# Start-up of the first FFN: one-k-tile opening visits with their own weight packing, earlier weight prefetch, a new split-product order, and accumulator copies shared between two engines

A Trainium2 kernel in Tile, reviewed for correctness before it was run.

## The reference

~~~python
import math
import numpy as np
import jax, jax.numpy as jnp
from jax import lax
D_MODEL = 2048
BATCH = 1
SEQ = 256
DEPTH = 1
N_SUB = 3
DIFF_HEADS = 8
DIFF_QK_DIM = 64
DIFF_V_DIM = 2 * DIFF_QK_DIM
DN_HEADS = 8
DN_K_DIM = 128
DN_V_DIM = 128
DN_CONV = 4
DN_CHUNK = 64
DT_MIN = 1e-3
DT_MAX = 1e-1
D_FF = ((8 * D_MODEL // 3 + 255) // 256) * 256
REL_BUCKETS = 32
REL_MAX_DIST = 128
Q_BLOCK = 128
DEEPNORM_ALPHA = (2 * DEPTH) ** 0.25
DEEPNORM_BETA = (8 * DEPTH) ** -0.25
LN_EPS = 1e-5
RMS_EPS = 1e-6
IN_SIZES = (DIFF_HEADS * 2 * DIFF_QK_DIM, DIFF_HEADS * 2 * DIFF_QK_DIM, DIFF_HEADS * DIFF_V_DIM,
            DN_HEADS * DN_K_DIM, DN_HEADS * DN_K_DIM, DN_HEADS * DN_V_DIM, DN_HEADS * DN_V_DIM,
            DN_HEADS, DN_HEADS, D_MODEL, D_MODEL)
D_IN = sum(IN_SIZES)
kernel_name = 'hybrid_diffattn_gdn_macaron_deepnorm_adaln'
def layer_norm(x, g, b):
    xf = x.astype(jnp.float32)
    mu = xf.mean(-1, keepdims=True)
    var = jnp.square(xf - mu).mean(-1, keepdims=True)
    return ((xf - mu) * lax.rsqrt(var + LN_EPS) * g.astype(jnp.float32) + b.astype(jnp.float32)).astype(x.dtype)
def rms_norm(x, w, eps):
    xf = x.astype(jnp.float32)
    return (xf * lax.rsqrt(jnp.mean(xf * xf, -1, keepdims=True) + eps) * w.astype(jnp.float32)).astype(x.dtype)
def l2_normalize(x):
    return x * lax.rsqrt(jnp.sum(x * x, -1, keepdims=True) + RMS_EPS)
def split_cols(t, sizes):
    return jnp.split(t, np.cumsum(sizes)[:-1].tolist(), axis=-1)
def swiglu_ffn(h, w_in, w_out):
    g, u = jnp.split(h @ w_in, 2, axis=-1)
    return (jax.nn.silu(g) * u) @ w_out
def t5_bucket(rel):
    n = jnp.maximum(rel, 0)
    max_exact = REL_BUCKETS // 2
    nf = jnp.maximum(n, max_exact).astype(jnp.float32)
    large = max_exact + (jnp.log(nf / max_exact) / math.log(REL_MAX_DIST / max_exact)
                         * (REL_BUCKETS - max_exact)).astype(jnp.int32)
    large = jnp.minimum(large, REL_BUCKETS - 1)
    return jnp.where(n < max_exact, n, large)
def diff_attention(q, k, v, lam, rel_bias):
    B, S, H, _, dk = q.shape
    nblk = S // Q_BLOCK
    qb = q.reshape(B, nblk, Q_BLOCK, H, 2, dk).swapaxes(0, 1)
    kpos = jnp.arange(S, dtype=jnp.int32)
    scale = DIFF_QK_DIM ** -0.5
    def block(args):
        qi, bi = args
        qpos = bi * Q_BLOCK + jnp.arange(Q_BLOCK, dtype=jnp.int32)
        rel = qpos[:, None] - kpos[None, :]
        bias = rel_bias[t5_bucket(rel)].astype(jnp.float32).transpose(2, 0, 1)
        s = jnp.einsum('bqhmd,bkhmd->bhmqk', qi, k).astype(jnp.float32) * scale
        s = s + bias[None, :, None]
        s = jnp.where(rel >= 0, s, -jnp.inf)
        p = jax.nn.softmax(s, axis=-1)
        p = p[:, :, 0] - lam * p[:, :, 1]
        return jnp.einsum('bhqk,bkhd->bqhd', p.astype(v.dtype), v)
    o = lax.map(block, (qb, jnp.arange(nblk, dtype=jnp.int32)))
    return o.swapaxes(0, 1).reshape(B, S, H, v.shape[-1])
def gated_delta_rule(q, k, v, g, beta):
    B, S, H, dk = q.shape
    dv = v.shape[-1]
    C = DN_CHUNK
    N = S // C
    c5 = lambda t: t.reshape(B, N, C, H, t.shape[-1]).transpose(1, 0, 3, 2, 4)
    c4 = lambda t: t.reshape(B, N, C, H).transpose(1, 0, 3, 2)
    qc, kc, vc = c5(q), c5(k), c5(v)
    gc, bc = c4(g), c4(beta)
    G = jnp.cumsum(gc, axis=-1)
    tril = jnp.tril(jnp.ones((C, C), bool))
    strict = jnp.tril(jnp.ones((C, C), bool), -1)
    gdiff = G[..., :, None] - G[..., None, :]
    decay = jnp.where(tril, jnp.exp(jnp.where(tril, gdiff, 0.0)), 0.0)
    kb = kc * bc[..., None]
    A = jnp.where(strict, jnp.einsum('nbhid,nbhjd->nbhij', kb, kc) * decay, 0.0)
    eye = jnp.eye(C, dtype=jnp.float32)
    T = lax.linalg.triangular_solve(A + eye, jnp.broadcast_to(eye, A.shape), left_side=True,
                                    lower=True, unit_diagonal=True)
    u = T @ (vc * bc[..., None])
    w = T @ (kb * jnp.exp(G)[..., None])
    qk = jnp.where(tril, jnp.einsum('nbhid,nbhjd->nbhij', qc, kc) * decay, 0.0)
    q_dec = qc * jnp.exp(G)[..., None]
    k_dec = kc * jnp.exp(G[..., -1:] - G)[..., None]
    g_last = jnp.exp(G[..., -1])
    def step(state, inp):
        u_c, w_c, qd_c, kd_c, qk_c, gl_c = inp
        v_new = u_c - w_c @ state
        o = qd_c @ state + qk_c @ v_new
        state = state * gl_c[..., None, None] + jnp.einsum('bhcd,bhce->bhde', kd_c, v_new)
        return state, o
    s0 = jnp.zeros((B, H, dk, dv), jnp.float32)
    _, o = lax.scan(step, s0, (u, w, q_dec, k_dec, qk, g_last))
    return o.transpose(1, 0, 3, 2, 4).reshape(B, S, H, dv)
def hybrid_mixer(h, w_in, conv_w, a_log, dt_bias, dn_norm_w, lam_params, subln_w, rel_bias,
                 w_a, w_b, w_o, lam_init):
    B, S, _ = h.shape
    dq, dk_, dv_, nq, nk, nv, nz, nb, na, ga, gb = split_cols(h @ w_in, IN_SIZES)
    lp = lam_params.astype(jnp.float32)
    lam = jnp.exp(jnp.sum(lp[0] * lp[1])) - jnp.exp(jnp.sum(lp[2] * lp[3])) + lam_init
    ya = diff_attention(dq.reshape(B, S, DIFF_HEADS, 2, DIFF_QK_DIM),
                        dk_.reshape(B, S, DIFF_HEADS, 2, DIFF_QK_DIM),
                        dv_.reshape(B, S, DIFF_HEADS, DIFF_V_DIM), lam, rel_bias)
    ya = rms_norm(ya, subln_w, LN_EPS) * (1.0 - lam_init)
    ya = ya.reshape(B, S, DIFF_HEADS * DIFF_V_DIM) @ w_a
    qkv = jnp.concatenate([nq, nk, nv], axis=-1)
    ch = qkv.shape[-1]
    qkv = lax.conv_general_dilated(qkv, conv_w[:, None, :], window_strides=(1,),
                                   padding=((DN_CONV - 1, 0),),
                                   dimension_numbers=('NWC', 'WIO', 'NWC'), feature_group_count=ch)
    qkv = jax.nn.silu(qkv).astype(jnp.float32)
    cq, ck, cv = split_cols(qkv, (DN_HEADS * DN_K_DIM, DN_HEADS * DN_K_DIM, DN_HEADS * DN_V_DIM))
    q = l2_normalize(cq.reshape(B, S, DN_HEADS, DN_K_DIM)) * (DN_K_DIM ** -0.5)
    k = l2_normalize(ck.reshape(B, S, DN_HEADS, DN_K_DIM))
    v = cv.reshape(B, S, DN_HEADS, DN_V_DIM)
    beta = jax.nn.sigmoid(nb.astype(jnp.float32))
    g = -jnp.exp(a_log.astype(jnp.float32)) * jax.nn.softplus(na.astype(jnp.float32) + dt_bias.astype(jnp.float32))
    o = gated_delta_rule(q, k, v, g, beta)
    o = rms_norm(o, dn_norm_w, RMS_EPS) * jax.nn.silu(nz.reshape(B, S, DN_HEADS, DN_V_DIM).astype(jnp.float32))
    yb = o.reshape(B, S, DN_HEADS * DN_V_DIM).astype(h.dtype) @ w_b
    merged = jax.nn.sigmoid(ga) * ya + jax.nn.sigmoid(gb) * yb
    return merged @ w_o
def setup_inputs(seed: int = 0) -> dict:
    key = jax.random.key(seed)
    ks = jax.random.split(key, 20)
    f32 = jnp.float32
    nrm = lambda kk, shape, s: jax.random.normal(kk, shape, f32) * s
    diff_v_w = DIFF_HEADS * DIFF_V_DIM
    dn_v_w = DN_HEADS * DN_V_DIM
    conv_ch = 2 * DN_HEADS * DN_K_DIM + dn_v_w
    dt = jnp.exp(jax.random.uniform(ks[11], (DEPTH, DN_HEADS), f32, math.log(DT_MIN), math.log(DT_MAX)))
    return {
        'x': nrm(ks[0], (BATCH, SEQ, D_MODEL), 1.0),
        'c': nrm(ks[1], (BATCH, D_MODEL), 1.0),
        'w_ada': nrm(ks[2], (DEPTH, D_MODEL, N_SUB * 3 * D_MODEL), 0.5 * D_MODEL ** -0.5),
        'b_ada': nrm(ks[3], (DEPTH, N_SUB * 3 * D_MODEL), 0.02),
        'ln_g': 1.0 + nrm(ks[4], (DEPTH, N_SUB, D_MODEL), 0.02),
        'ln_b': nrm(ks[5], (DEPTH, N_SUB, D_MODEL), 0.02),
        'w_ffn_in': nrm(ks[6], (DEPTH, 2, D_MODEL, 2 * D_FF), D_MODEL ** -0.5),
        'w_ffn_out': nrm(ks[7], (DEPTH, 2, D_FF, D_MODEL), DEEPNORM_BETA * D_FF ** -0.5),
        'w_in': nrm(ks[8], (DEPTH, D_MODEL, D_IN), D_MODEL ** -0.5),
        'conv_w': nrm(ks[9], (DEPTH, DN_CONV, conv_ch), DN_CONV ** -0.5),
        'dn_a_log': jnp.log(jax.random.uniform(ks[10], (DEPTH, DN_HEADS), f32, 1.0, 16.0)),
        'dn_dt_bias': dt + jnp.log(-jnp.expm1(-dt)),
        'dn_norm_w': 1.0 + nrm(ks[12], (DEPTH, DN_V_DIM), 0.02),
        'diff_lambda': nrm(ks[13], (DEPTH, 4, DIFF_QK_DIM), 0.1),
        'diff_subln_w': 1.0 + nrm(ks[14], (DEPTH, DIFF_V_DIM), 0.02),
        'rel_bias': nrm(ks[15], (REL_BUCKETS, DIFF_HEADS), 0.5),
        'w_branch_a': nrm(ks[16], (DEPTH, diff_v_w, D_MODEL), diff_v_w ** -0.5),
        'w_branch_b': nrm(ks[17], (DEPTH, dn_v_w, D_MODEL), dn_v_w ** -0.5),
        'w_out': nrm(ks[18], (DEPTH, D_MODEL, D_MODEL), DEEPNORM_BETA * D_MODEL ** -0.5),
    }
def reference(x, c, w_ada, b_ada, ln_g, ln_b, w_ffn_in, w_ffn_out, w_in, conv_w, dn_a_log,
              dn_dt_bias, dn_norm_w, diff_lambda, diff_subln_w, rel_bias, w_branch_a, w_branch_b, w_out):
    B = x.shape[0]
    for l in range(DEPTH):
        lam_init = 0.8 - 0.6 * math.exp(-0.3 * l)
        ada = (jax.nn.silu(c) @ w_ada[l] + b_ada[l]).reshape(B, N_SUB, 3, D_MODEL)
        shift, scale, gate = ada[:, :, 0, None], ada[:, :, 1, None], ada[:, :, 2, None]
        y = swiglu_ffn(x * (1.0 + scale[:, 0]) + shift[:, 0], w_ffn_in[l, 0], w_ffn_out[l, 0])
        x = layer_norm(DEEPNORM_ALPHA * x + 0.5 * gate[:, 0] * y, ln_g[l, 0], ln_b[l, 0])
        y = hybrid_mixer(x * (1.0 + scale[:, 1]) + shift[:, 1], w_in[l], conv_w[l], dn_a_log[l],
                         dn_dt_bias[l], dn_norm_w[l], diff_lambda[l], diff_subln_w[l], rel_bias,
                         w_branch_a[l], w_branch_b[l], w_out[l], lam_init)
        x = layer_norm(DEEPNORM_ALPHA * x + gate[:, 1] * y, ln_g[l, 1], ln_b[l, 1])
        y = swiglu_ffn(x * (1.0 + scale[:, 2]) + shift[:, 2], w_ffn_in[l, 1], w_ffn_out[l, 1])
        x = layer_norm(DEEPNORM_ALPHA * x + 0.5 * gate[:, 2] * y, ln_g[l, 2], ln_b[l, 2])
    return x
_drawn_inputs = setup_inputs
def setup_inputs(seed=0):
    import zlib
    import numpy as np
    out = dict(_drawn_inputs(seed))
    spreads = {}
    factors = {'b_ada': 6.099,
     'dn_a_log': 8.0,
     'dn_dt_bias': 3.017,
     'dn_norm_w': 8.0,
     'diff_lambda': 8.0,
     'diff_subln_w': 8.0,
     'rel_bias': 3.955}
    for name, (base, spread) in spreads.items():
        noise = np.random.default_rng([zlib.crc32(name.encode()), seed]).standard_normal(out[name].shape)
        drawn = base * np.exp(spread * noise) if base else spread * noise
        out[name] = __import__('jax').numpy.asarray(drawn.astype(out[name].dtype))
    for name, factor in factors.items():
        out[name] = (out[name] * factor).astype(out[name].dtype)
    return out
~~~

## The kernel before

This version passed the check below.

Parts that the change does not touch are left out, as marked.

~~~python
import math
from contextlib import ExitStack
import concourse.bass as bass
import concourse.tile as tile
from concourse import mybir
from concourse._compat import with_exitstack
F32 = mybir.dt.float32
F32R = mybir.dt.float32r
I32 = mybir.dt.int32
AF = mybir.ActivationFunctionType
ALU = mybir.AluOpType
AX = mybir.AxisListType
PSUM = bass.MemoryType.PSUM
DRAM = bass.MemoryType.DRAM
D = 2048
S = 256
DFF = 5632
KT = D // 128
NPAIR = DFF // 128
NH = 8
LN_EPS = 1e-5
RMS_EPS = 1e-6
ALPHA = 2.0 ** 0.25
LAM_INIT = 0.8 - 0.6 * math.exp(0.0)
NEG = -1.0e30
BLK = 16
LEVELS = (128 // BLK).bit_length() - 1
SIZES = {0: (28, 16), 2: (24, 20)}
VISITS = ((0, 2, 0, 7), (2, 2, 0, 7), (4, 4, 0, 7), (8, 4, 0, 3), (8, 8, 3, 7), (12, 4, 0, 3))
SRAW = 4
FIRST_LOADS = (0, 1)
DEPTH = 3
PACE = 2.5
START_LO = (1, 1, 1, 2, 0, 0)
RAWB = 6
WB = 4
MARGIN = 0.9
MIXER_JOBS = [("d", 0), ("v", 0), ("d", 1), ("a", 0), ("d", 2), ("a", 1), ("d", 3), ("a", 2), ("a", 3)]
POOL_LO = 0
TAIL = 2
LAST_TAIL = 5
MORE0 = 12
X_PACE = 8.0
MIXER_ADA = [(2, 0)]
TAIL_ADA = [(1, 2), (2, 1)]
FFN_ADA = [(0, 2), (1, 0), (1, 1)]
FFN_PACE = 4.0
GATE_PACE = 6.0
TAIL_PACE = 4.6
class _Thread:
    def __init__(self, k, gen):
        self.k, self.gen, self.ready, self.done = k, gen, k.t, False
    def step(self):
        k = self.k
# ... lines 55 to 58 left out
        except StopIteration:
            self.done = True
            k.threads.remove(self)
class _Engine:
    def __init__(self, k, eng, fixed, per):
        self.k, self.eng, self.fixed, self.per, self.t = k, eng, fixed, per, 0.0
    def __getattr__(self, name):
        f = getattr(self.eng, name)
        def call(*args, **kw):
            out = kw["out"] if "out" in kw else args[0]
# ... lines 69 to 72 left out
class _Kernel:
    def __init__(self, tc):
# ... lines 75 to 85 left out
        self.depth = RAWB
    def uid(self):
        self.n += 1
        return self.n
    def spawn(self, gen):
        th = _Thread(self, gen)
        self.threads.append(th)
        return th
    def pump(self):
        for th in sorted(self.threads, key=lambda x: x.ready):
            if not th.done and th.ready <= self.t:
                th.step()
        self.chain = self.t + 0.2
# ... lines 99 to 103 left out
    def bank(self, shape, name):
        if len(self.users) == 4:
            th = self.users.pop(0)
            if th is not None:
                self.wait(lambda: th.done)
        self.users.append(None)
        return self.psm.tile(shape, F32, tag="mm", name=f"{name}{self.uid()}")
    def read(self, gen, back=1):
        th = self.spawn(gen)
        self.users[-back] = th
        return th
    def mm3(self, ps, lhs, rhs, start, stop):
        mm = self.nc.tensor.matmul
        mm(ps, lhsT=lhs[0], rhs=rhs[0], start=start, stop=False, skip_group_check=True)
        mm(ps, lhsT=lhs[0], rhs=rhs[1], start=False, stop=False, skip_group_check=True)
        mm(ps, lhsT=lhs[1], rhs=rhs[0], start=False, stop=stop, skip_group_check=True)
        self.t += 3 * _cols(ps) * 4.22e-4
    def mm(self, ps, lhsT, rhs, start=True, stop=True):
        self.nc.tensor.matmul(ps, lhsT=lhsT, rhs=rhs, start=start, stop=stop, skip_group_check=True)
        self.t += max(0.213, _cols(ps) * 1.67e-3)
        self.chain = max(self.chain, self.t + 0.2)
    def tr(self, ps, src, ident=None):
        self.nc.tensor.transpose(ps, src, self.ident if ident is None else ident)
        self.t += 0.107
        self.chain = max(self.chain, self.t + 0.2)
# ... lines 129 to 131 left out
    def _dma(self):
        i = self.nd
        self.came[i] = self.load(self.through.get(i - RAWB, 0.0))
        raw = self.rawp.tile([128, 1024], F32, tag="raw", name=f"raw{i}")
# ... lines 136 to 138 left out
    def _split(self):
# ... lines 140 to 150 left out
        else:
            hi, lo = [self.wp.tile([128, 1024], F32R, tag=x, name=f"{x}{i}") for x in ("hi", "lo")]
        chain, self.chain = self.chain, self.came.pop(i)
        self.A.activation(hi, raw, AF.Copy)
        eng = self.P if self.pool_lo and i % self.pool_lo == 0 else self.V
        eng.tensor_tensor(lo, raw, hi.bitcast(F32), ALU.subtract)
        self.through[i] = self.chain
        self.chain = chain
        self.split[i] = (hi, lo)
        self.ns += 1
    def ahead(self, upto):
        n = len(self.plan)
        while True:
            if self.nd < min(n, self.ns + self.depth):
                self._dma()
            elif self.ns < min(n, upto + 1):
                self._split()
            else:
                break
    def hold(self, first, n):
        u = self.uid()
        bufs = [self.htp.tile([128, KT, S], F32R, tag=f"h_{x}", name=f"held_{x}{u}").rearrange("p a b -> p (a b)")
                for x in ("hi", "lo")]
        for i in range(n):
            self.held[first + i] = [b[:, i * 1024:(i + 1) * 1024] for b in bufs]
    def weights(self, held=0):
        while self.plan[self.nu][1] is not None:
            self.nu += 1
        i = self.nu
        upto, n = i, WB - 1 - held
        while n and upto + 1 < len(self.plan):
            upto += 1
            n -= self.plan[upto][1] is None and upto not in self.held
        self.ahead(upto)
        self.nu += 1
# ... lines 186 to 197 left out
def _rsqrt(k, pool, y, x, tag):
    k.V.tensor_scalar(y.bitcast(I32), x.bitcast(I32), 1, None, ALU.arith_shift_right)
    k.V.tensor_scalar(y.bitcast(I32), y.bitcast(I32), -1, 0x5F3759DF, ALU.mult, ALU.add)
    t = pool.tile(list(x.shape), F32, tag=tag, name=f"{tag}{k.uid()}")
    for _ in range(3):
        k.V.tensor_tensor(t, y, y, ALU.mult)
        k.V.scalar_tensor_tensor(t, t, -0.5, x, ALU.mult, ALU.mult)
        k.V.scalar_tensor_tensor(y, t, 1.5, y, ALU.add, ALU.mult)
def _products(k, ps, w, kt0, nkt, acts, first, last):
    nb = len(acts)
    hv, lv = [x.rearrange("p (k b m) -> p k b m", k=nkt, b=nb) for x in w]
    for j in range(nkt):
        for b in range(nb):
            acts[b].need(k, kt0 + j)
            ah, al = acts[b]
            k.mm3(ps[:, b, :], (hv[:, j, b, :], lv[:, j, b, :]),
                  (ah[:, kt0 + j, :], al[:, kt0 + j, :]),
                  start=(first and j == 0 and b == 0),
                  stop=(last and j == nkt - 1))
            k.pump()
def _wstat(k, n, acts):
    ps = k.bank([128, 2, 256], "mm")
    nkt = 8 // len(acts)
    for c in range(n):
        _products(k, ps, k.weights(), c * nkt, nkt, acts, c == 0, c == n - 1)
    return ps
def _tile(part, kt):
    return part[kt] if isinstance(part, dict) else part[:, kt, :]
def _xprod(k, ps, w, act, kt, j, t, lo, hi, last, first=0):
    act.need(k, kt)
    sl = slice(j * 512 + lo, j * 512 + hi)
    tk = slice(t * 128, (t + 1) * 128)
    k.mm3(ps[:, lo:hi], (_tile(act[0], kt)[:, tk], _tile(act[1], kt)[:, tk]), (w[0][:, sl], w[1][:, sl]),
          start=(kt == first), stop=(kt == last))
    k.pump()
def _xbanks(k, kt0, n, act, name="mx"):
    pss = [k.bank([128, 512], name) for _ in range(2)]
    for c in range(n // 2):
        w = k.weights()
        for j in range(2):
            for t in range(2):
                _xprod(k, pss[t], w, act, kt0 + 2 * c + j, j, t, 0, 512, kt0 + n - 1, kt0)
    return pss
def _xstat(k, n, act, done, tail=0):
    pss = [k.bank([128, 512], "mx") for _ in range(2)]
    halves = [(0, 512)]
    pss = [[ps] for ps in pss]
    if tail:
        halves = [(0, 256), (256, 512)]
        pss = [[pss[0][0], pss[1][0]],
               [k.pss.tile([128, 512], F32, tag="sm", name=f"mx{k.uid()}") for _ in range(2)]]
    def part(c, w, j, t, i):
        lo, hi = halves[i]
        _xprod(k, pss[t][i], w, act, 2 * c + j, j, t, lo, hi, 2 * n - 1)
    more = max(0, tail - WB)
    if more:
        k.hold(k.nu + n - tail, more)
    for c in range(n - tail):
        w = k.weights()
        for j in range(2):
            for t in range(2):
                for i in range(len(halves)):
                    part(c, w, j, t, i)
    if not tail:
        for t in range(2):
            k.read(done(t, pss[t][0], 0, 512), 2 - t)
        return
    ws = [k.weights(max(0, i - more)) for i in range(tail)]
    for t in range(2):
        for i, (lo, hi) in enumerate(halves):
            for c in range(n - tail, n):
                for j in range(2):
                    part(c, ws[c - n + tail], j, t, i)
            for _ in done(t, pss[t][i], lo, hi):
                pass
def _ada_row(k, pool):
    k.crow = [pool.tile([128, 1024], F32, tag=f"row{n}", name=f"row{n}") for n in range(2)]
    for kt in range(KT):
        k.mm(k.crow[kt // 8][:, kt % 8 * 128:(kt % 8 + 1) * 128], k.cs[:, kt:kt + 1].to_broadcast([128, 128]), k.ident)
def _ada_keep(k):
    row = k.pp.tile([128, 2, 1024], F32, tag="crow", name="crow")
    for n in range(2):
        k.A.activation(row[:, n, :], k.crow[n], AF.Copy)
    k.crow = [row[:, n, :] for n in range(2)]
def _ada_dot(k, raw, half, sub, kind, f, tmp, d):
# ... lines 283 to 285 left out
class _Ada:
    def __init__(self, k, a, pool, items, interval):
# ... lines 288 to 290 left out
        for sub, kind in items:
            if kind == 2:
                d = pool.tile([128, D], F32, tag="gate", name=f"gate{sub}")
                self.steps += [(sub, kind, n, i) for n in range(4) for i in range(8)]
            else:
                d = k.pp.tile([128, KT], F32, tag=f"ada{sub}{kind}", name=f"ada{sub}{kind}")
# ... lines 297 to 300 left out
    def load(self, s):
# ... lines 302 to 304 left out
        raw = self.pool.tile([128, 1024], F32, tag="araw", name=f"ar{self.k.uid()}", bufs=2)
# ... lines 306 to 308 left out
    def run(self):
# ... lines 310 to 312 left out
        due = k.t
        acc = tmp = None
        bias = self.pool.tile([128, 512], F32, tag="bin", name=f"bin{k.uid()}")
        nc.gpsimd.memset(bias, 0.0)
# ... lines 317 to 319 left out
        for s, (sub, kind, n, i) in enumerate(self.steps):
# ... lines 321 to 324 left out
            if kind < 2:
                if i == 0:
                    tmp = k.smallp.tile([128, 1], F32, tag="tmp", name=f"tmp{k.uid()}")
                _ada_dot(k, raw, i, sub, kind, n, tmp, d[:, n:n + 1])
                self.load(s + 2)
                continue
            if i == 0:
                acc = self.pool.tile([128, 512], F32, tag="acc", name=f"acc{k.uid()}", bufs=1)
            for j in range(2):
                kt = 2 * i + j
                c, w = k.cs[:, kt:kt + 1], raw[:, j * 512:(j + 1) * 512]
                if kt == 0:
                    k.V.scalar_tensor_tensor(acc, w, c, bias, ALU.mult, ALU.add)
                    if n < 3:
                        load_bias(sub, n + 1)
                else:
                    k.V.scalar_tensor_tensor(acc, w, c, acc, ALU.mult, ALU.add)
            self.load(s + 2)
            if i < 7:
                continue
            yield
            hi = self.pool.tile([128, 512], F32R, tag="acchi", name=f"acchi{k.uid()}", bufs=1)
            lo = self.pool.tile([128, 512], F32R, tag="acclo", name=f"acclo{k.uid()}", bufs=1)
            _split(k, hi, lo, acc)
            yield
            ps = k.pss.tile([128, 512], F32, tag="sm", name=f"aps{k.uid()}")
            k.mm(ps, k.ones, hi, stop=False)
            k.mm(ps, k.ones, lo, start=False)
            k.A.activation(d[:, n * 512:(n + 1) * 512], ps, AF.Copy)
            self.ready.add((sub, kind, n))
class _More:
    def __init__(self, k):
        self.k, self.dst = k, {}
    def add(self, raw, sub, kind, f, i):
        k = self.k
        if (sub, kind) not in self.dst:
            self.dst[(sub, kind)] = k.pp.tile([128, KT], F32, tag=f"ada{sub}{kind}", name=f"ada{sub}{kind}")
        if i == 0:
            self.tmp = k.smallp.tile([128, 1], F32, tag="tmp", name=f"tmp{k.uid()}")
        _ada_dot(k, raw, i, sub, kind, f, self.tmp, self.dst[(sub, kind)][:, f:f + 1])
def _affine(k, sub, ln, shT, scT):
    nc = k.nc
    A = k.pp.tile([128, KT], F32, tag="affA", name=f"affA{sub}")
    B = k.pp.tile([128, KT], F32, tag="affB", name=f"affB{sub}")
    s1 = k.smallp.tile([128, KT], F32, tag="s1", name=f"s1_{sub}")
# ... lines 370 to 374 left out
class _H(list):
# ... lines 376 to 379 left out
    def job(self, f, th):
        self.threads[f] = th
        self.all.append(th)
    def need(self, k, kt):
        if self.ready <= kt:
            k.wait(lambda: self.ready > kt)
        k.t = max(k.t, self.when.pop(kt, 0.0))
        th = self.threads.pop(kt, None)
        if th is not None:
            k.wait(lambda: th.done)
def _new_h(k):
    u = k.uid()
    h = _H([k.htp.tile([128, KT, S], F32R, tag=f"h_{x}", name=f"h_{x}{u}") for x in ("hi", "lo")])
    h.ready = 0
    return h
def _h_tile(k, pool, h, f, src, A, B):
    nc = k.nc
    hf = pool.tile([128, S], F32, tag="hf", name=f"hf{k.uid()}", bufs=3)
# ... lines 398 to 404 left out
class _Ln:
    def __init__(self, k):
        u = k.uid()
        self.k = k
        self.st = k.smallp.tile([128, 2, 8, 6], F32, tag="st", name=f"st{u}", bufs=1)
        self.rs = k.smallp.tile([128, 2, 3], F32, tag="rs", name=f"rs{u}", bufs=1)
        self.mv = k.smallp.tile([128, 2, 2], F32, tag="mv", name=f"mv{u}", bufs=1)
# ... lines 412 to 417 left out
    def factors(self, t):
# ... lines 419 to 421 left out
        k.V.tensor_tensor(rs[:, t, 1:2], rs[:, t, 2:3], rs[:, t, 0:1], ALU.mult)
    def norm(self, t, q, eng=None):
        x = self.k.x[t][:, q * 512:(q + 1) * 512]
        r, b = self.rs[:, t, 0:1], self.rs[:, t, 1:2]
# ... lines 426 to 429 left out
class _Next:
# ... lines 431 to 448 left out
    def rest(self, ln):
# ... lines 450 to 452 left out
        k.xd = k.drp.tile([128, 2, D], F32, tag="xd", name=f"xd{self.idx}")
# ... lines 454 to 457 left out
        def bank(g):
            ps = k.pss.tile([128, 2, 256], F32, tag="sm", name=f"lnt{k.uid()}")
# ... lines 460 to 500 left out
class _Last:
    def __init__(self, k, a, out):
        self.k, self.a, self.out = k, a, out
    def load(self):
        yield 100.0
        self.gb = [self.k.lnp.tile([128, D], F32, tag=f"ln{n}", name=f"ln{n}") for n in "gb"]
# ... lines 507 to 536 left out
def _load_x(k, a, pool, rows, tags, idx, delay, pace):
# ... lines 538 to 540 left out
    x = [pool.tile([128, D], F32, tag=tags[t], name=f"x{k.uid()}") for t in range(2)]
# ... lines 542 to 547 left out
    for q in range(4 if idx is not None else 0):
        sl = slice(q * 512, (q + 1) * 512)
        g, b = [rows.tile([128, 512], F32, tag=n, name=f"{n}{k.uid()}", bufs=1) for n in ("rowg", "rowb")]
# ... lines 551 to 558 left out
def _residual(k, n, t, ps, lo, hi, gate, first, st):
    sl = slice(n * 512 + lo, n * 512 + hi)
    tt = k.lnp.tile([128, 512], F32, tag="res", name=f"res{k.uid()}", bufs=2)[:, lo:hi]
# ... lines 562 to 567 left out
    if st is not None:
        for c in range(lo, hi, 256):
            k.V.bn_stats(st[:, t, 2 * n + c // 256, :], k.x[t][:, n * 512 + c:n * 512 + c + 256])
def _y_blocks(k, nchunk, act, ada, sub, first, ln, finish, tail):
    for n in range(4):
        last = ln is not None and n == 3
        def ready(n=n):
            return (sub, 2, n) in ada.ready and k.x is not None
        def done(t, ps, lo, hi, n=n, last=last):
            while not ready(n):
                yield 0.5
# ... lines 579 to 592 left out
def _ffn_block(k, hid, b, before, banks, accs=None):
# ... lines 594 to 600 left out
    def gate(t, ps):
# ... lines 602 to 605 left out
        sg[t] = k.hp.tile([128, 512], F32, tag=f"sg{t}", name=f"sg{k.uid()}")
# ... lines 607 to 613 left out
    def turn(ups):
# ... lines 615 to 617 left out
        for g in range(2):
            ps = k.pss.tile([128, 2, S], F32, tag="sm", name=f"hT{k.uid()}")
# ... lines 620 to 625 left out
            for q, j in enumerate(js):
                both = k.hp.tile([128, 2, S], F32R, tag=f"hid{j}", name=f"hid{k.uid()}")
# ... lines 628 to 639 left out
def _ffn(k, a, h, sub, items, interval, start, pre, finish, tail):
    tc = k.tc
    ln = _Ln(k)
    with ExitStack() as fs:
        k.hp = hp = fs.enter_context(tc.tile_pool(name=f"hid{sub}", bufs=1))
        for half, size in enumerate(SIZES[sub]):
# ... lines 646 to 648 left out
            if half == 0:
                def side():
                    k.pss = k.pss or k.ctx.enter_context(tc.tile_pool(name="pss", bufs=4, space=PSUM))
                    ada = _Ada(k, a, fs.enter_context(tc.tile_pool(name=f"ada{sub}", bufs=1)), items, interval)
                    k.lnp = fs.enter_context(tc.tile_pool(name=f"ln{sub}", bufs=1))
# ... lines 654 to 670 left out
def _tanh_silu2(k, dst, y):
    th = k.dp.tile(list(y.shape), F32, tag="th", name=f"th{k.uid()}", bufs=1)
# ... lines 673 to 691 left out
def _gate_proj(k, h):
# ... lines 693 to 702 left out
    gT = k.dp.tile([128, S], F32, tag="yf", name="gT")[0:16, :]
    k.A.activation(gT, ps[0:16, 0:S], AF.Copy)
    return gT
def _gates(k, gT):
    nc, dp = k.nc, k.dp
    yield
    pn = k.pss.tile([128, 512], F32, tag="sm", name="gpn")
# ... lines 710 to 712 left out
    def tl(name, shape=(128, 2, 8)):
        return dp.tile(list(shape), F32, tag=name, name=name)
# ... lines 715 to 740 left out
    GT = tl("GT", (16, 128))
    yield
    pG = k.pss.tile([128, 512], F32, tag="sm", name="pG")
# ... lines 744 to 746 left out
    pL = k.pss.tile([128, 512], F32, tag="sm", name="pL")
# ... lines 748 to 755 left out
def _delta_pair(k, g, kq2, v2, nz, yb, before, stage):
    dp = k.dp
    def tl(name, shape, bufs=1):
        return dp.tile(list(shape), F32, tag=f"d_{name}", name=f"{name}_{k.uid()}", bufs=bufs)
    def sm(name):
        return k.pss.tile([128, 512], F32, tag="sm", name=f"{name}_{k.uid()}")
# ... lines 762 to 765 left out
    C = [(h, t) for h in range(2) for t in range(2)]
# ... lines 767 to 783 left out
    NQ = tl("NQ", (128, 4, 2, 128), 2)
# ... lines 785 to 857 left out
    for l in range(BLK - 1):
        m = BLK - 1 - l
        R = quad(prs[l // 8][0][:, reg(l % 8, 4 * BLK)])
# ... lines 861 to 865 left out
    U = tl("U", (128, 4, 2, 128))
# ... lines 867 to 875 left out
    for lv in range(LEVELS):
# ... lines 877 to 879 left out
        Y = tl("Y", (128, 4, 16, 8)).rearrange("p c b i -> p c (b i)")
# ... lines 881 to 963 left out
def _rel_bias(k, a):
    nc = k.nc
    rb = k.lnp.tile([32, 8], F32, tag="rbt", name="rbt")
    oh = k.lnp.tile([32, 384], F32, tag="oh", name="oh")
    mk = k.lnp.tile([8, 384], F32, tag="mk", name="mk")
# ... lines 969 to 972 left out
    ps = k.pss.tile([128, 512], F32, tag="sm", name="rb")
    k.mm(ps[0:8, 0:384], rb, oh)
    f = k.lnp.tile([8, 384], F32, tag="rf", name="rf")
    k.V.scalar_tensor_tensor(f, ps[0:8, 0:384], 8.0, mk, ALU.mult, ALU.add)
    yield 40.0
    row = k.drp.tile([8, 384], F32, name="rel_row")
    k.rel = k.drp.tile([8, 128, 384], F32, name="rel_dram")
# ... lines 980 to 983 left out
def _lambda(k, a):
    nc = k.nc
    lp = k.lnp.tile([128, 4, 64], F32, tag="lp", name="lp")
    nc.sync.dma_start(lp.rearrange("p a b -> p (a b)"), a["diff_lambda"].to_broadcast([128, 256]))
    pr = k.lnp.tile([128, 2, 64], F32, tag="lpr", name="lpr")
    s = k.lnp.tile([128, 2], F32, tag="lps", name="lps")
    k.lam = k.pp.tile([128, 1], F32, tag="lam", name="lam")
# ... lines 991 to 997 left out
class _Attention:
# ... lines 999 to 1003 left out
    def load(self, hh):
        k = self.k
        b = k.dp.tile([128, S], F32, tag="bias", name=f"bias{hh}", bufs=2)
# ... lines 1007 to 1009 left out
    def job(self, ps):
        k, hh = self.k, len(self.heads)
        k.wait(lambda: self.past >= hh - 1)
        qkT = k.dp.tile([128, 2, S], F32, tag="qkT", name=f"qkT{hh}", bufs=2)
# ... lines 1014 to 1022 left out
def _attn_head(k, hh, qkT, at, dv, ya):
    dp = k.dp
    bias = at.bias[hh]
    def tl(name, shape, bufs=1):
        return dp.tile(list(shape), F32, tag=name, name=f"{name}_{k.uid()}", bufs=bufs)
    def sm(name):
        return k.pss.tile([128, 512], F32, tag="sm", name=f"{name}_{k.uid()}")
# ... lines 1030 to 1058 left out
    pt = sm("pT")
    for i, (t, j) in enumerate(((0, 0), (1, 0), (1, 1))):
        k.tr(pt[:, i * 128:(i + 1) * 128], e[:, t, 0, j * 128:(j + 1) * 128])
    pT = tl("pTs", (128, 3, 128))
    k.A.activation(pT, pt[:, 0:384].rearrange("p (i j) -> p i j", i=3), AF.Copy)
    at.past = hh + 1
    yield
    po = sm("av")
    for i, (t, j) in enumerate(((0, 0), (1, 0), (1, 1))):
        k.mm(po[:, t * 128:(t + 1) * 128], pT[:, i, :], dv[:, j, hh * 128:(hh + 1) * 128],
             start=(j == 0), stop=(j == t))
# ... lines 1070 to 1088 left out
def _mixer_consts(k, a):
    for n, src, shape in (("convw", "conv_w", [128, 24, 4]), ("tri", "c_tri", [128, 128]),
# ... lines 1091 to 1093 left out
        setattr(k, n, k.dp.tile(shape, F32, tag=n, name=n))
# ... lines 1095 to 1097 left out
def _mixer(k, a, h, pre, mk_ada, finish):
    nc, tc = k.nc, k.tc
    acts = [h, h]
    with ExitStack() as mctx:
        mp = mctx.enter_context(tc.tile_pool(name="mp", bufs=1))
        ya = _H([mp.tile([128, NH, S], F32R, tag=f"ya{x}", name=f"ya{x}") for x in "hl"])
        yb = _H([mp.tile([128, NH, S], F32R, tag=f"yb{x}", name=f"yb{x}") for x in "hl"])
        k.V.tensor_scalar(k.dnw, k.dnw, 0.5, None, ALU.mult)
        k.V.tensor_scalar(k.sublnw, k.sublnw, 1.0 - LAM_INIT, None, ALU.mult)
        with tc.tile_pool(name="dp", bufs=1) as dp:
            k.dp = dp
            k.pool_lo = POOL_LO
            dv = dp.tile([128, 2, 1024], F32, tag="dv", name="dv")
# ... lines 1111 to 1113 left out
            def conv(y, ps, blks, back=1):
                convs.append(k.read(_conv_silu(k, y, ps, blks, convs[-1:]), back))
            def delta_jobs(g):
                if g >= 2:
                    k.wait(lambda: delta[g - 2].done)
                kq2 = []
                for hd in (2 * g, 2 * g + 1):
                    ps = _wstat(k, 4, acts) if g else pre[hd]
                    t = dp.tile([128, 2, S], F32, tag="kq2", name=f"kq2_{hd}", bufs=4)
                    conv(t, ps, (8 + hd, hd), 1 if g else 2 - hd)
                    kq2.append(t)
                if g == 0:
                    before.append(k.spawn(_gates(k, _gate_proj(k, h))))
                ps = _wstat(k, 4, acts)
                v2 = dp.tile([128, 2, S], F32, tag="v2", name=f"v2_{g}", bufs=2)
                conv(v2, ps, (16 + 2 * g, 17 + 2 * g))
                bf = convs[-1:] + before
                delta.append(k.spawn(_delta_pair(k, g, kq2, v2, nz, yb, bf, stage)))
            def attn_jobs(g):
                ps = _wstat(k, 4, acts)
                if g >= 2:
                    k.wait(lambda: delta[g - 2].done)
                z2 = dp.tile([128, 2, S], F32, tag="nz2", name=f"nz2_{g}", bufs=2)
# ... lines 1137 to 1140 left out
            for part, g in MIXER_JOBS:
# ... lines 1142 to 1145 left out
                else:
                    for n in range(2):
                        def done(t, ps, lo, hi, n=n):
                            yield 0.3
                            k.A.activation(dv[:, t, n * 512:(n + 1) * 512], ps, AF.Copy)
                        _xstat(k, 8, h, done)
            pgs = [_wstat(k, 4, acts) for _ in range(3)]
            k.wait(lambda: attn.done() and all(d.done for d in delta))
        k.pool_lo = 0
        ada = mk_ada(mctx.enter_context(tc.tile_pool(name="ada1", bufs=1)))
        xp = mctx.enter_context(tc.tile_pool(name="xp", bufs=1))
        mgp = mctx.enter_context(tc.tile_pool(name="mgp", bufs=1))
        mg = _H([mgp.tile([128, KT, S], F32R, tag=f"mg{x}", name=f"mg{x}") for x in "hl"])
        rowp = mctx.enter_context(tc.tile_pool(name="rowp", bufs=1))
        with tc.tile_pool(name="yp", bufs=1) as yp:
            ths = {}
            def gates(f, pg):
                ths[f] = yp.tile([128, 2, S], F32, tag="gth", name=f"gth{f}", bufs=4)
# ... lines 1164 to 1168 left out
            for f in range(KT):
# ... lines 1170 to 1172 left out
                m = yp.tile([128, S], F32, tag="mf", name=f"mf{f}", bufs=2)
# ... lines 1174 to 1177 left out
        k.lnp = mctx.enter_context(tc.tile_pool(name="ln1", bufs=1))
        return _y_blocks(k, 8, mg, ada, 1, True, _Ln(k), finish, TAIL)
def _first_h(k, a, h, hp):
    nc = k.nc
    raws, xts, came = [], {}, []
    plan = [(f, i, kind) for f in range(KT) for i in range(2) for kind in range(2)]
    def loadx(f):
        if f < KT:
            xts[f] = hp.tile([128, 2, S], F32, tag="xt", name=f"xt{f}", bufs=3)
            nc.sync.dma_start(xts[f], a["xT"][:, f:f + 2, :])
    def load():
        i = len(raws)
        if i < len(plan):
            f, half, kind = plan[i]
            raws.append(hp.tile([128, 1024], F32, tag="sraw", name=f"sar{i}", bufs=SRAW))
            nc.sync.dma_start(raws[i], a["w_ada"][0, kind, f, half])
            came.append(k.load(k.chain))
    for i in range(SRAW):
        load()
        if i == 3:
            loadx(0)
    loadx(2)
    due = 0.0
    for i, (f, half, kind) in enumerate(plan):
        yield max(came[i], due) - k.t
        if i == 8:
            due = k.t
        if i >= 8:
            due += PACE
        if half == kind == 0:
            tmp = k.smallp.tile([128, 2], F32, tag="tmp2", name=f"tmp{f}")
            ab = k.smallp.tile([128, 2], F32, tag="ab", name=f"ab{f}")
        _ada_dot(k, raws[i], half, 0, kind, f, tmp[:, kind:kind + 1], ab[:, kind:kind + 1])
        raws[i] = None
        load()
        if i in FIRST_LOADS:
            k._dma()
        if half and kind:
            _h_tile(k, hp, h, f, xts[f // 2 * 2][:, f % 2, :], ab[:, 1:2], ab[:, 0:1])
            if f % 2:
                loadx(f + 3)
            h.when[f] = k.chain
            h.ready = f + 1
            if f == 0:
                k.depth = DEPTH
                k.ahead(1)
# ... lines 1224 to 1226 left out
def tile_hybrid_block(ctx: ExitStack, tc: tile.TileContext, names, aps):
# ... lines 1228 to 1233 left out
    k.pp = pp = ctx.enter_context(tc.tile_pool(name="pp", bufs=1))
    k.rawp = ctx.enter_context(tc.tile_pool(name="rawp", bufs=RAWB))
    k.wp = ctx.enter_context(tc.tile_pool(name="wp", bufs=WB))
    k.htp = ctx.enter_context(tc.tile_pool(name="htp", bufs=1))
    k.smallp = ctx.enter_context(tc.tile_pool(name="smallp", bufs=2))
    k.drp = ctx.enter_context(tc.tile_pool(name="drp", bufs=1, space=DRAM))
    def const(name, src, shape):
        t = pp.tile(list(shape), F32, tag=name, name=name)
# ... lines 1242 to 1247 left out
    one = k.rawp.tile([128, 1024], F32, tag="raw", name="one")[:, 0:128]
    k.V.memset(one, 1.0)
    k.ones = pp.tile([128, 128], F32R, tag="ones", name="ones")
    k.V.tensor_copy(k.ones, one)
    k.V.tensor_scalar(k.badaT[:, 0, 1, :], k.badaT[:, 0, 1, :], 1.0, None, ALU.add)
    k.eps = pp.tile([128, 16], F32, tag="eps", name="eps")[:, 0:1]
# ... lines 1254 to 1257 left out
    for sub in range(2):
        j0 = 0
        for half, size in enumerate(SIZES[2 * sub]):
            if sub or half:
                plan += [a[f"w_ffn_in{sub}"][i, b, c] for b in range(j0, j0 + size // 4) for i in range(2)
# ... lines 1263 to 1288 left out
    vecs = [(sub, kind, f, i) for sub, kind in MIXER_ADA for f in range(KT) for i in range(2)]
    for i, w in enumerate(plan):
        k.plan.append((w, None))
        while vecs and i >= n0 + MORE0 and len(vecs) * (n1 - MORE0 - n0) > (n1 - 1 - i) * 32 * len(MIXER_ADA):
            v = vecs.pop(0)
            k.plan.append((a["w_ada"][v], v))
    k.pss, k.ctx = None, ctx
    k.psm = ctx.enter_context(tc.tile_pool(name="psm", bufs=4, space=PSUM))
    def add(acc, ps, first):
        yield 0.3
        if first:
            k.A.activation(acc, ps, AF.Copy)
        else:
            k.V.tensor_tensor(acc, acc, ps, ALU.add)
    def start(h, hid, side):
        ada = None
        with ExitStack() as st:
            hp = st.enter_context(tc.tile_pool(name="first", bufs=1))
            rp = st.enter_context(tc.tile_pool(name="rowps", bufs=1, space=PSUM))
            first = k.spawn(_first_h(k, a, h, hp))
            _ada_row(k, rp)
            first.step()
            accs = [k.hp.tile([128, 2, S], F32, tag=f"hid{j}", name=f"acc{j}").rearrange("p a b -> p (a b)")
                    for j in range(hid.ready)]
            for (kt0, n, ba, bb), lo in zip(VISITS, START_LO):
                h.need(k, kt0)
                k.pool_lo = lo
                for b in range(ba, bb):
                    if kt0 + n < KT:
                        for i in range(2):
                            for t, ps in enumerate(_xbanks(k, kt0, n, h, "mms")):
                                k.read(add(accs[4 * b + 2 * i + t], ps, kt0 == 0), 2 - t)
                        continue
                    def banks(i):
                        nonlocal first, ada
                        pss = _xbanks(k, kt0, n, h, "mms")
                        if first is not None:
                            k.wait(lambda: first.done)
                            first = None
                            _ada_keep(k)
                            st.close()
                            ada = side()
                        return pss
                    _ffn_block(k, hid, b, hid.all[-1:], banks, accs)
            k.pool_lo = 0
        return ada
# ... lines 1335 to 1346 left out
    def prep1(ada):
        d = {**ada.dst, **k.more.dst}
        return _affine(k, 2, 1, d[(2, 0)], d[(2, 1)])
    h, pre = _ffn(k, a, h, 0, FFN_ADA, FFN_PACE, start, None, _Next(k, 0, prep0, False), TAIL)
    h, pre = _mixer(k, a, h, pre, lambda pool: _Ada(k, a, pool, TAIL_ADA, TAIL_PACE), _Next(k, 1, prep1, True))
    last = _Last(k, a, out)
    k.spawn(last.load())
    _ffn(k, a, h, 2, [(2, 2)], 6.0, None, pre, last, LAST_TAIL)
def _bucket(np, rel):
    n = np.maximum(rel, 0)
    nf = np.maximum(n, 16).astype(np.float32)
    large = 16 + (np.log(nf / np.float32(16)) / np.float32(math.log(8.0)) * np.float32(16)).astype(np.int32)
    return np.where(n < 16, n, np.minimum(large, 31))
def _constants(np):
    f = np.float32
    p = np.arange(128)
    c = {}
    c["c_ident"] = np.eye(128, dtype=f)
    c["c_tri"] = (p[:, None] <= p[None, :]).astype(f)
    sl = np.zeros((128, 128), f)
    sl[127, :] = 1
    c["c_sel_last"] = sl
    mm = np.full((128, 2, 128), NEG, f)
    mm[:, 0, :][p[:, None] < p[None, :]] = 0
    mm[:, 1, :][p[:, None] <= p[None, :]] = 0
    c["c_maskmin"] = mm
    c["c_blk"] = np.repeat((p[:, None] // BLK == np.arange(128 // BLK)[None, :])[:, :, None], BLK, 2).astype(f)
    c["c_ic"] = (p[:, None] % BLK == np.arange(BLK)[None, :]).astype(f)
    off = np.zeros((128, LEVELS, 128), f)
    for i in range(LEVELS):
        b = p // (BLK << i)
        off[:, i, :] = (b[:, None] == b[None, :] + 1) & (b[:, None] % 2 == 1)
    c["c_offm"] = off
    rel = 255 - np.arange(384)
    oh = np.zeros((32, 384), f)
    oh[_bucket(np, rel), np.arange(384)] = 1
    c["c_onehot"] = oh
    c["c_relmask"] = np.repeat(np.where(rel < 0, NEG, 0.0).astype(f)[None, :], 8, 0)
    return c
def _layout(inputs, np):
    g = {n: np.asarray(v) for n, v in inputs.items()}
    r = {}
    def chunks_w(w, nb):
        kk, m = w.shape
        nkt = 8 // nb
        blocks = m // 128
        v = w.reshape(kk // (128 * nkt), nkt, 128, blocks // nb, nb, 128)
        return v.transpose(3, 0, 2, 1, 4, 5).reshape(blocks // nb, kk // (128 * nkt), 128, 1024)
    def chunks_x(w):
        kk, m = w.shape
        v = w.reshape(kk // 256, 2, 128, m // 512, 512)
        return v.transpose(3, 0, 2, 1, 4).reshape(m // 512, kk // 256, 128, 1024)
    def pair(*cols):
        kk = cols[0].shape[0]
        n = cols[0].shape[1] // 128
        return np.stack([c.reshape(kk, n, 128) for c in cols], 2).reshape(kk, -1)
    x = g["x"].reshape(S, D)
    r["x"] = x.reshape(2, 128, D).transpose(1, 0, 2)
    r["xT"] = x.T.reshape(KT, 128, S).transpose(1, 0, 2)
    r["cT"] = g["c"].reshape(KT, 128).T
    wa = g["w_ada"].reshape(D, 3, 3, D)
    ba = g["b_ada"].reshape(3, 3, D)
    r["w_ada"] = wa[:, :, 0:2].transpose(1, 2, 3, 0).reshape(3, 2, KT, 128, 2, 1024).transpose(0, 1, 2, 4, 3, 5)
    r["w_gate"] = np.stack([chunks_x(wa[:, i, 2]) for i in range(3)])
    r["b_gate"] = ba[:, 2]
    r["b_adaT"] = ba[:, 0:2].reshape(3, 2, KT, 128).transpose(3, 0, 1, 2)
    r["ln_g"] = g["ln_g"].reshape(3, D)
    r["ln_b"] = g["ln_b"].reshape(3, D)
    r["ln_gT"] = r["ln_g"].reshape(3, KT, 128).transpose(2, 0, 1)
    r["ln_bT"] = r["ln_b"].reshape(3, KT, 128).transpose(2, 0, 1)
    wi = g["w_ffn_in"].reshape(2, D, 2 * DFF)
    for sub in range(2):
        j0 = (NPAIR if sub else SIZES[0][1]) * 128
        r[f"w_ffn_in{sub}"] = np.stack([chunks_x(wi[sub][:, DFF * i - j0:DFF * i]) for i in (1, 2)])
    first = []
    for kt0, n, ba, bb in VISITS:
        w = wi[0][kt0 * 128:(kt0 + n) * 128]
        w = np.stack([chunks_x(w[:, DFF * i + ba * 512:DFF * i + bb * 512]) for i in range(2)], 1)
        first.append(w.reshape(-1, 128, 1024))
    r["w_first"] = np.concatenate(first, 0)
    for sub in range(2):
        w = g["w_ffn_out"].reshape(2, DFF, D)[sub]
        cut = SIZES[2 * sub][0] * 128
        r[f"w_ffn_out{sub}0"], r[f"w_ffn_out{sub}1"] = chunks_x(w[:cut]), chunks_x(w[cut:])
    w = g["w_in"].reshape(D, -1)
    dq, dk, dv, nq, nk, nv, nz = [w[:, 1024 * i:1024 * (i + 1)] for i in range(7)]
    b0 = 7168
    r["w_ba"] = chunks_w(np.concatenate([w[:, b0:b0 + 16], np.zeros((D, 112), np.float32)], 1), 1)[0]
    r["w_kq"] = chunks_w(pair(nk, nq), 2)
    r["w_nv"] = chunks_w(nv, 2)
# ... lines 1437 to 1439 left out
    r["w_gab"] = chunks_w(pair(w[:, b0 + 16:b0 + 16 + D], w[:, b0 + 16 + D:]), 2)
    wba, wbb = g["w_branch_a"].reshape(1024, D), g["w_branch_b"].reshape(1024, D)
    r["w_br"] = chunks_w(pair(wba, wbb), 2)
    r["w_out"] = chunks_x(g["w_out"].reshape(D, D))
    r["conv_w"] = g["conv_w"].reshape(4, 24, 128).transpose(2, 1, 0)
    r["dn_a_log"] = g["dn_a_log"].reshape(1, 8)
    r["dn_dt_bias"] = g["dn_dt_bias"].reshape(1, 8)
    r["dn_norm_w"] = g["dn_norm_w"].reshape(128, 1)
    r["diff_subln_w"] = g["diff_subln_w"].reshape(128, 1)
    r["diff_lambda"] = g["diff_lambda"].reshape(1, 256)
    r["rel_bias"] = g["rel_bias"]
    r.update(_constants(np))
    return {n: np.ascontiguousarray(v) for n, v in r.items()}
def kernel(**inputs):
    import numpy as _np
# ... lines 1455 to 1458 left out
    arrs = _layout(inputs, _np)
    nc = _bacc.Bacc("TRN2", target_bir_lowering=False, num_devices=1, dynamic_dma_scratch_size=1024)
    arrays, args = {}, []
    for name, v in arrs.items():
        arrays[f"in_{name}_dram"] = v
        args.append(nc.dram_tensor(f"in_{name}_dram", v.shape, _mybir.dt.from_np(v.dtype), kind="ExternalInput").ap())
    args.append(nc.dram_tensor("out_0_dram", (S, D), F32, kind="ExternalOutput").ap())
    with _tile.TileContext(nc) as tc:
        tile_hybrid_block(tc, list(arrs), args)
    r = _run(nc, [arrays], core_ids=[0])
    return r.results[0]["out_0_dram"].reshape(1, S, D)
~~~

## The change

The first FFN should start its matmuls as soon as one k-tile of the modulated input exists, so the opening two-tile visit becomes two one-tile visits. Their weight chunks hold the gate and up columns of one block side by side and feed four PSUM banks at once. Four weight chunks are requested before the adaLN loop begins. The activation-stationary products use the low part of the weights last, and the first accumulator copies are shared between ScalarE and VectorE.

~~~diff
--- before.py
+++ after.py
@@ -25,14 +25,13 @@
 NEG = -1.0e30
 BLK = 16
 LEVELS = (128 // BLK).bit_length() - 1
 SIZES = {0: (28, 16), 2: (24, 20)}
-VISITS = ((0, 2, 0, 7), (2, 2, 0, 7), (4, 4, 0, 7), (8, 4, 0, 3), (8, 8, 3, 7), (12, 4, 0, 3))
+VISITS = ((0, 1, 0, 7), (1, 1, 0, 7), (2, 2, 0, 7), (4, 4, 0, 7), (8, 4, 0, 3), (8, 8, 3, 7), (12, 4, 0, 3))
 SRAW = 4
-FIRST_LOADS = (0, 1)
 DEPTH = 3
 PACE = 2.5
-START_LO = (1, 1, 1, 2, 0, 0)
+START_LO = (1, 1, 1, 1, 2, 0, 0)
 RAWB = 6
 WB = 4
 MARGIN = 0.9
 MIXER_JOBS = [("d", 0), ("v", 0), ("d", 1), ("a", 0), ("d", 2), ("a", 1), ("d", 3), ("a", 2), ("a", 3)]
@@ -111,13 +110,12 @@
     def read(self, gen, back=1):
         th = self.spawn(gen)
         self.users[-back] = th
         return th
-    def mm3(self, ps, lhs, rhs, start, stop):
-        mm = self.nc.tensor.matmul
-        mm(ps, lhsT=lhs[0], rhs=rhs[0], start=start, stop=False, skip_group_check=True)
-        mm(ps, lhsT=lhs[0], rhs=rhs[1], start=False, stop=False, skip_group_check=True)
-        mm(ps, lhsT=lhs[1], rhs=rhs[0], start=False, stop=stop, skip_group_check=True)
+    def mm3(self, ps, lhs, rhs, start, stop, order=((0, 0), (0, 1), (1, 0))):
+        for n, (i, j) in enumerate(order):
+            self.nc.tensor.matmul(ps, lhsT=lhs[i], rhs=rhs[j], start=start and n == 0, stop=stop and n == 2,
+                                  skip_group_check=True)
         self.t += 3 * _cols(ps) * 4.22e-4
     def mm(self, ps, lhsT, rhs, start=True, stop=True):
         self.nc.tensor.matmul(ps, lhsT=lhsT, rhs=rhs, start=start, stop=stop, skip_group_check=True)
         self.t += max(0.213, _cols(ps) * 1.67e-3)
@@ -227,9 +225,9 @@
     act.need(k, kt)
     sl = slice(j * 512 + lo, j * 512 + hi)
     tk = slice(t * 128, (t + 1) * 128)
     k.mm3(ps[:, lo:hi], (_tile(act[0], kt)[:, tk], _tile(act[1], kt)[:, tk]), (w[0][:, sl], w[1][:, sl]),
-          start=(kt == first), stop=(kt == last))
+          start=(kt == first), stop=(kt == last), order=((0, 0), (1, 0), (0, 1)))
     k.pump()
 def _xbanks(k, kt0, n, act, name="mx"):
     pss = [k.bank([128, 512], name) for _ in range(2)]
     for c in range(n // 2):
@@ -1195,8 +1193,10 @@
     for i in range(SRAW):
         load()
         if i == 3:
             loadx(0)
+    for i in range(4):
+        k._dma()
     loadx(2)
     due = 0.0
     for i, (f, half, kind) in enumerate(plan):
         yield max(came[i], due) - k.t
@@ -1209,10 +1209,8 @@
             ab = k.smallp.tile([128, 2], F32, tag="ab", name=f"ab{f}")
         _ada_dot(k, raws[i], half, 0, kind, f, tmp[:, kind:kind + 1], ab[:, kind:kind + 1])
         raws[i] = None
         load()
-        if i in FIRST_LOADS:
-            k._dma()
         if half and kind:
             _h_tile(k, hp, h, f, xts[f // 2 * 2][:, f % 2, :], ab[:, 1:2], ab[:, 0:1])
             if f % 2:
                 loadx(f + 3)
@@ -1296,9 +1294,10 @@
     k.psm = ctx.enter_context(tc.tile_pool(name="psm", bufs=4, space=PSUM))
     def add(acc, ps, first):
         yield 0.3
         if first:
-            k.A.activation(acc, ps, AF.Copy)
+            eng = (k.A.copy, k.V.tensor_copy)[k.uid() % 2]
+            eng(acc, ps)
         else:
             k.V.tensor_tensor(acc, acc, ps, ALU.add)
     def start(h, hid, side):
         ada = None
@@ -1312,8 +1311,17 @@
                     for j in range(hid.ready)]
             for (kt0, n, ba, bb), lo in zip(VISITS, START_LO):
                 h.need(k, kt0)
                 k.pool_lo = lo
+                if n == 1:
+                    for b in range(ba, bb):
+                        w = k.weights()
+                        pss = [k.bank([128, 512], "mms") for _ in range(4)]
+                        for q, ps in enumerate(pss):
+                            _xprod(k, ps, w, h, kt0, q // 2, q % 2, 0, 512, kt0, kt0)
+                        for q, ps in enumerate(pss):
+                            k.read(add(accs[4 * b + q], ps, kt0 == 0), 4 - q)
+                    continue
                 for b in range(ba, bb):
                     if kt0 + n < KT:
                         for i in range(2):
                             for t, ps in enumerate(_xbanks(k, kt0, n, h, "mms")):
@@ -1420,8 +1428,12 @@
         r[f"w_ffn_in{sub}"] = np.stack([chunks_x(wi[sub][:, DFF * i - j0:DFF * i]) for i in (1, 2)])
     first = []
     for kt0, n, ba, bb in VISITS:
         w = wi[0][kt0 * 128:(kt0 + n) * 128]
+        if n == 1:
+            w = np.stack([w[:, DFF * i:][:, ba * 512:bb * 512].reshape(128, bb - ba, 512) for i in range(2)], 1)
+            first.append(w.transpose(2, 0, 1, 3).reshape(-1, 128, 1024))
+            continue
         w = np.stack([chunks_x(w[:, DFF * i + ba * 512:DFF * i + bb * 512]) for i in range(2)], 1)
         first.append(w.reshape(-1, 128, 1024))
     r["w_first"] = np.concatenate(first, 0)
     for sub in range(2):
~~~

## The check

The check is the build for the chip, then a run in the instruction-level simulator with its race detector on. The run must end, and the outputs must be finite and agree with the reference within bounds. The ways it can end:

A. it passes
B. a data race: two accesses to the same memory (SBUF, PSUM or DRAM) that nothing orders, a PSUM bank conflict among them
C. a semaphore race: a wait that different increments can meet, or an increment or clear that is not ordered with a wait and can change what the wait sees
D. deadlock or hang: instructions wait on each other for ever, whether the build finds the cycle, the simulator stops, or the run times out
E. NaN or inf turns up in an output or on the way
F. wrong values: finite, but they differ from the reference by more than the check allows
G. a read of memory that was never written or still holds another tile's data, or an access out of bounds
H. the build refuses the kernel: no space, an operand or instruction that the hardware rules do not allow, or a check of the builder such as low-precision accumulation
I. the chip stops the program with an error

## The review, before the run

**Weight layout against use.** For `n == 1`, `_layout` stacks to (128, 2, 7, 512), and `transpose(2, 0, 1, 3)` followed by the reshape gives seven [128, 1024] chunks. Gate is in columns 0–511 and up in 512–1023.

The kernel calls `_xprod(k, ps, w, h, kt0, q // 2, q % 2, 0, 512, kt0, kt0)`. So j = q//2 selects gate or up through `j * 512 + lo`, and t = q%2 selects the token half. The target `accs[4 * b + q]` equals the older `accs[4 * b + 2 * i + t]`. The largest index is 4·6+3 = 27, and there are 28 accumulators.

**Chunk count against plan.** Before: 14+14+28+12+32+12 = 112 chunks in `w_first`. After: 7+7+14+28+12+32+12 = 112. The order is visit, then b, and in the one-tile visits each b takes one `k.weights()`, which matches the packing.

The code that puts `w_first` into the plan is not shown. An array length or a sum of n·(bb−ba) gives 112. A count using `n // 2` would lose 14 chunks. This place deserves the least trust.

`START_LO` has seven entries for seven visits, so `zip` drops none.

**PSUM banks.** Each `ps` is [128, 512] fp32, one full 2 KiB bank. `first == last == kt0` gives start on the first of three matmuls and stop on the third. As the Trainium skill's PSUM page explains, a starting matmul clears the written-bits of its whole bank, and here no other group shares that bank.

Four `k.bank` calls fill `users` with four `None` entries. `k.read(..., 4 - q)` then replaces entries −4 to −1 in order. No thread alive in this phase calls `bank`, so those indices cannot shift.

The next block's four `bank` calls pop those threads and wait for `th.done`, so every read is emitted before its slot is written again. The following two-bank `_xbanks` calls pop the same list in the same order.

**Split-weight slots.** `weights()` splits up to i+3 with `WB = 4`. Split i+3 takes the slot of chunk i−1, whose matmuls were all emitted in the previous block.

ScalarE meets split i+3 before the copies of block i−1. That split waits on the matmuls of i−1, which wait on copies of block i−2 and on weight splits and input tiles, all emitted earlier. There is no cycle.

**Raw slots.** Four early `_dma()` calls plus the `one` tile occupy five of `RAWB = 6` slots. At f = 0, depth becomes 3 and `ahead(1)` runs with nd = 4 and ns = 0. It splits chunk 0, splits chunk 1, then issues one load, giving nd = 5. `weights()` for chunk 0 ends at ns = 4, nd = 7, with three raws live. The plan is filled before `start` runs.

**Accumulators.** `kt0 == 0` holds only for the first visit, so all 28 accumulators are initialised once. Visit (1, 1) adds with `V.tensor_tensor`. Copies of the same accumulator finish before the adds are emitted, because bank reuse waits on their threads. Tile orders a ScalarE or VectorE write against the later VectorE add. `k.uid() % 2` only selects an engine; both calls take `(acc, ps)`, and `_Engine` reads the output from `args[0]`. Both engines may read PSUM.

**Product order.** `mm3` with `((0, 0), (1, 0), (0, 1))` sums the same three products: hi·hi, lo·hi, hi·lo. Start applies only at n = 0 and stop only at n = 2. `_products` keeps the default order. Only rounding order changes.

**Space and readiness.** No new SBUF tag or larger tile appears. PSUM remains four `mm` banks plus two row tiles of two banks each, eight in all, until `st.close()`. `h.need(k, kt0)` and the `need` inside `_xprod` guard each k-tile, and an odd `kt0` needs no pairing.

**Closing odds.** A 91%, B 1%, C 1%, D 2%, E 0.5%, F 2.5%, G 1%, H 0.5%, I 0.5%.

Forecast: A

## The result

The version passed the check. It also gave the right result on a Trainium2 chip.

## Which parts matter

Each of these was run through the same check:

- the change without its part at lines 29 to 34 (from `VISITS = ((0, 2, 0, 7), (2, 2, 0, 7), (4, 4, 0, 7), (8, 4, 0, 3), (8, `) of the kernel before: passed the check
- the change without its part at lines 231 to 1199 (from `start=(kt == first), stop=(kt == last))`) of the kernel before: passed the check

## Why

The check passed, and a Trainium2 run gave the right result. The explanations below come from the printed code. No slip named here was run.

**Accumulation start.** The one-tile branch calls `_xprod(k, ps, w, h, kt0, q // 2, q % 2, 0, 512, kt0, kt0)`. With `first` and `last` both equal to `kt0`, each bank starts afresh in visit (0, 1) and in visit (1, 1). Had the last argument been left at its default `first=0`, visit (1, 1) would have had `start` false. Its products would then have been added to what an earlier block left in that bank.

Inside `mm3`, `start=start and n == 0` limits the start to one of the three products whatever their order. Passing `start` to all three would have kept only the last product, because a starting matmul overwrites its output.

**Four banks at once.** `k.bank` fills `users` with four `None` entries, and `k.read(add(...), 4 - q)` replaces positions −4, −3, −2 and −1. The next block's `bank` calls pop these threads and run `self.wait(lambda: th.done)`. Each copy is therefore emitted before the next tile of that slot is written, and Tile orders the matmul after the copy. With the default `back=1`, all four threads would have landed in the last entry. The other three banks would then have carried no thread to wait for.

**Split-weight slots.** At chunk i, `weights()` emits splits up to i+3, and `WB = 4` puts split i+3 in the slot of chunk i−1. In code order come the copies of block i−2, then the matmuls of block i−1, then split i+3, then the copies of block i−1. The split waits for those matmuls, and they wait for copies, weight splits and input tiles that come earlier in code order. The chain always points backwards in code order, so it has no cycle.

**Early loads.** The four `_dma()` calls put nd at 4. At f = 0, `ahead(1)` with depth 3 splits chunks 0 and 1 and issues one load, so nd = 5. The first `weights()` ends at ns = 4 and nd = 7. Three raw tiles are then waiting to be split, within `RAWB = 6`.

**Packing and tables.** `transpose(2, 0, 1, 3)` gives gate columns 0–511 and up columns 512–1023, which `q // 2` selects. Both chunk counts are 112. `START_LO` has seven entries for seven visits. With six, `zip` would have dropped visit (12, 4, 0, 3) and left its chunks in the plan.

**What the left-out runs show.** Without lines 29 to 34, `VISITS` has no one-tile entry, so both `n == 1` branches are idle. The four early loads, the new product order and the shared copies still passed with the old visits.

Lines 231 to 1199, counted back from the omitted block at 1224, should cover the `order` argument in `_xprod` and the four-load loop. The removal of the `FIRST_LOADS` test lies beyond that range. On this reading nothing was prefetched, `ahead(1)` issued the loads itself, and the version still passed. Neither part is needed for correctness.

**What stays open.** No run isolates the alternation of copy engines. The plan construction, `wait` and `_dma` are partly or wholly left out above, so their share rests on the passing result. Nothing shown measures speed.

## On a chip

A simulator pass leaves real timing open. The Trainium skill's page "PSUM — Partial Sum Buffer" says that two engines on one bank and quadrant at once raise an error, and that the bits persist between kernels. Here each one-tile group owns a whole bank and starts with `start` true, and the chip run came out right, though nothing shown says how many times it was run.

## The review in hindsight

The forecast of A was right. The deciding step was the bank and slot trace. It followed `4 - q` through `users`, showed that the next four `bank` calls wait for those threads, and placed split i+3 against the copies of blocks i−1 and i−2. That closed both the reuse of PSUM and the possible wait cycle with lines of code. The counts of 112 chunks, 28 accumulators and seven `START_LO` entries closed the indexing.

The review gave the least trust to the unshown plan code for `w_first`, which might have counted with `n // 2`. The passing result answers that doubt: losing 14 chunks would have shifted every later weight.

One sentence is loose: "Copies of the same accumulator finish before the adds are emitted, because bank reuse waits on their threads." A done thread means that the copy has been emitted, not that it has executed. Tile's dependency tracking orders the execution, as the review's next sentence says, so the conclusion stands.

## What to carry to other kernels

When a loop is cut into smaller visits, recount every table that runs beside it: packed chunks, per-visit settings joined by `zip`, and the arguments that decide where accumulation starts. When one block takes all the banks of a rotating pool, check that each bank has its own reader registered before the next block asks for one. When split products are reordered, tie the start flag to the position in the sequence, because the PSUM page says that a starting matmul overwrites its output.
